# A change to a kernel

A Trainium2 kernel in raw Bass. Each change is traced through the code before it is run; then its result is given, and at the end why.

## The inputs

From the reference program:

~~~python
D_MODEL = 1024
BATCH = 1
SEQ = 256
DEPTH = 1
RET_HEADS = 8
RET_HEAD_DIM = 64
RET_WIDTH = RET_HEADS * RET_HEAD_DIM
RET_CHUNK = 128
MLA_HEADS = 8
MLA_NOPE_DIM = 64
MLA_ROPE_DIM = 32
MLA_V_DIM = 64
MLA_Q_RANK = 256
MLA_KV_RANK = 128
MLA_WIDTH = MLA_HEADS * MLA_V_DIM
MIX_WIDTH = RET_WIDTH + MLA_WIDTH
IN_WIDTH = 4 * RET_WIDTH + MLA_Q_RANK + MLA_KV_RANK + MLA_ROPE_DIM
D_FF = 2816
CONV_WIDTH = 3
Q_BLOCK = 128
ROPE_BASE = 10000.0
EPS = 1e-6
DEPTH_2 = 2
GRID_W = 64
CTX_LEN = 256
LN_EPS = 1e-5
HEAD_DIM = 64
N_HEADS_A = D_MODEL // (2 * HEAD_DIM)
V_DIM = 2 * HEAD_DIM
QK_W = N_HEADS_A * 2 * HEAD_DIM
V_W = N_HEADS_A * V_DIM
ATTN_OUT = V_W
ATTN_SCALE = HEAD_DIM ** -0.5
ROPE_AXIS_PAIRS = HEAD_DIM // 4
CHUNK = 128
SGU_GROUPS = 4
SGU_W = D_MODEL // 2
SGU_GC = SGU_W // SGU_GROUPS
AB_IN = 2 * QK_W + V_W + 2 * SGU_W
AB_OUT = ATTN_OUT + SGU_W
AB_SPLITS = [QK_W, 2 * QK_W, 2 * QK_W + V_W, 2 * QK_W + V_W + SGU_W]
POOL_WINDOWS = (2, 4, 8, 16)
P_HEADS = 8
def setup_inputs(seed=0):
    out = dict(first_inputs(seed))
    for name, value in second_inputs(seed + 1).items():
        if name != "x":
            out[name + "_2"] = value
    return out
def setup_inputs(seed=0):
    import zlib
    import numpy as np
    out = dict(_drawn_inputs(seed))
    spreads = {}
    factors = {'ret_gn_w': 21.324,
     'mla_q_norm_w': 8.0,
     'mla_kv_norm_w': 7.782,
     'ffn_norm_w': 3.328,
     'conv_b': 14.672,
     'ada_b_2': 2.952,
     'diff_lam_2': 5.43,
     'diff_norm_g_2': 21.4,
     'sgu_ln_g_2': 23.136,
     'sgu_ln_b_2': 47.829,
     'sgu_b_2': 7.76,
     'pool_scale_2': 4.804}
    for name, (base, spread) in spreads.items():
        noise = np.random.default_rng([zlib.crc32(name.encode()), seed]).standard_normal(out[name].shape)
        drawn = base * np.exp(spread * noise) if base else spread * noise
        out[name] = __import__('jax').numpy.asarray(drawn.astype(out[name].dtype))
    for name, factor in factors.items():
        out[name] = (out[name] * factor).astype(out[name].dtype)
    return out
~~~

## The kernel

This version passes the check below. Parts that the changes do not touch are left out, as marked.

~~~python
import math
import numpy as np
import concourse.bass as bass
from concourse import mybir
F32 = mybir.dt.float32
F32R = mybir.dt.float32r
F16 = mybir.dt.float16
U32 = mybir.dt.uint32
I32 = mybir.dt.int32
ALU = mybir.AluOpType
ACT = mybir.ActivationFunctionType
AX = mybir.AxisListType.X
SLOTS = 5
ASLOTS = 4
# ... lines 15 to 36 left out
T_IN, T_UQ, T_UKV, T_WO, T_UP, T_DN, T_AB, T_ABO = 0, 8, 10, 23, 31, 75, 97, 129
T_PEER = (141, 431)
T_PIN, T_PG, T_PO, T_END = 413, 421, 423, 703
STAGE = ([(T_IN, "in"), (T_UQ, "lat"), (T_UKV + 1, "in"), (T_WO, "wo"), (T_UP, "up"), (T_DN, "dn"), (T_AB, "ab"), (T_ABO, "abo"),
# ... lines 41 to 45 left out
def in_tile(i, p):
    return T_IN + 4 * i + p + (3 if i >= 2 else 0)
def heads(step, *lags):
    return tuple(step - lag if 0 <= step - lag < 8 else None for lag in lags)
# ... lines 50 to 80 left out
def ada_plan():
# ... lines 82 to 84 left out
    places = [("in", n) for n in (5, 7, 13, 14, 19, 20, 21)] + [("wo", 4)]
    places += [("up", 2 * f) for f in (2, 4, 6, 8, 10, 12, 14, 16, 20, 21)]
    places += [("dn", k) for k in range(20)] + [("dn", 8), ("dn", 16)]
    places.sort(key=lambda s: (("in", "wo", "up", "dn").index(s[0]), s[1]))
    places += [("v", 0, 68 + s + s // 5) for s in range(48)] + [("v", 1, 68 + 2 * s) for s in range(8)]
    for s, slot in enumerate(places):
        if s // 8 == 1:
            put("step0", s, *slot)
            put("step1", s, "up", slot[1] + 2)
        else:
            put("step", s, *slot)
    folds = [("wo_end",), ("up", 37), ("dn", 9), ("dn", 15), ("dn_end",)]
# ... lines 97 to 115 left out
class Plan:
    def __init__(self, nc, A, out):
# ... lines 118 to 123 left out
        self.ring = f("ring", [128, SLOTS, 1024])
# ... lines 125 to 143 left out
        self.aring = a("aring", 2048, [128, ASLOTS, 1024])
# ... lines 145 to 197 left out
        self.S = a("S", 0, [128, 128, 256])
# ... lines 199 to 215 left out
        self.vring = a("vring", 7168, [128, ASLOTS, 1024])
# ... lines 217 to 244 left out
        self.ald = [self.line(f"ada{i}_loaded") for i in range(ASLOTS)]
# ... lines 246 to 338 left out
def pe_fold(q, P, slot):
    for kind, i in ADA_PLAN.get(slot, []):
# ... lines 341 to 344 left out
        q.wait_ge(*P.ada_dve.at(("step", 8 * i + 7)))
# ... lines 346 to 348 left out
        if i == 0:
            q.wait_ge(*P.stage("wo")[2].at(("x1", 0, 1)))
        elif i in (9, 10):
            q.wait_ge(*P.stage("peer0")[2].at(("y", 1, 0)))
        if i in (2, 3):
            q.wait_ge(*P.stage("up")[2].at(("conv", 21)))
# ... lines 355 to 367 left out
    return (P.ada_act if ADA_TASK[i][1] in (2, 5) else P.ada_dve).at(("fold", i))
# ... lines 369 to 371 left out
def pe_in(q, P):
# ... lines 373 to 377 left out
    for i, c in enumerate(IN_CHUNK):
        w = 416 if c == 4 else 512
        for p in range(4):
# ... lines 381 to 400 left out
            elif (i, p) == (1, 3):
                pe_up_latents(q, P)
            elif (i, p) == (2, 2):
                pe_mla_queries(q, P)
            elif (i, p) == (2, 3):
                pe_mla_keys(q, P)
            elif i == 3:
                pe_ret_turn(q, P, p)
            elif (i, p) == (4, 3):
# ... lines 410 to 440 left out
def pe_up_latents(q, P):
# ... lines 442 to 452 left out
    sl = pe_take(q, P, T_UKV)
    for c in range(2):
        for tb in range(2):
# ... lines 456 to 458 left out
            t.then_inc(*pe.mark(("mk", c, tb), *([("used", T_UKV)] if c and tb else [])))
# ... lines 460 to 484 left out
def pe_mla_step(q, P, s):
# ... lines 486 to 497 left out
    if nt is not None:
# ... lines 499 to 502 left out
        elif nt < 6:
# ... lines 504 to 516 left out
def pe_ret_turn(q, P, g):
# ... lines 518 to 521 left out
    elif g == 1:
# ... lines 523 to 558 left out
def pe_mla_out(q, P):
    mdve = P.stage("mla")[2]
    pe = P.stage("wo")[0]
# ... lines 562 to 569 left out
def pe_turns(q, P, pe, banks, src, first, slot=None):
# ... lines 571 to 585 left out
def pe_wo(q, P):
    iact = P.stage("in")[1]
    rdve = P.stage("ret")[2]
    pe, act, dve = P.stage("wo")
    for j, halves in [(j, (0, 1)) for j in range(6)] + [(j, (tb,)) for tb in range(2) for j in (6, 7)]:
        c, p = WO_TILE[j]
        n = T_WO + j
# ... lines 593 to 607 left out
def pe_ret_out(q, P):
    rdve = P.stage("ret")[2]
    pe = P.stage("wo")[0]
# ... lines 611 to 617 left out
def pe_up(q, P):
    wpe, wact, wdve = P.stage("wo")
    pe, act, dve = P.stage("up")
# ... lines 621 to 623 left out
    for f in range(22):
        b = P.ps[f % 4]
        for part in range(2):
            n = T_UP + 2 * f + part
            sl = pe_take(q, P, n)
            if part == 0:
                if f >= 4:
                    q.wait_ge(*dve.at(("conv", f - 4)))
                elif f < 2:
# ... lines 633 to 639 left out
            pe_fold(q, P, ("up", 2 * f + part))
DN_BANK = (4, 5, 6, 0)
def pe_down(q, P):
    udve = P.stage("up")[2]
# ... lines 644 to 687 left out
def ab_bank(P, i, z, tb):
# ... lines 689 to 694 left out
    return fold_out(P, 2) if tb else P.stage("up")[2].at(("conv", 18))
def pe_diff_turn(q, P, name, hf):
# ... lines 697 to 699 left out
    for g in (2 * hf, 2 * hf + 1):
        if name == "QT":
            q.wait_ge(*dve.at(("KTc", g)))
        elif hf == 0:
            q.wait_ge(*bact.at(("turn", 2 * g + (1 if name == "KTc" else 5))))
        elif name == "KTc":
# ... lines 706 to 749 left out
def pe_abo(q, P):
# ... lines 751 to 761 left out
    def tile(c, j, halves=(0, 1)):
        n = T_ABO + 6 * c + j
        sl = pe_take(q, P, n)
        for ks in range(2):
# ... lines 766 to 768 left out
            for tb in halves:
                if k == 0 and tb == 0:
                    q.wait_ge(*dact.at(("x", 15, c)))
                elif k == 0:
# ... lines 773 to 807 left out
def pe_pool(q, P):
# ... lines 809 to 833 left out
    for k in range(8):
# ... lines 835 to 839 left out
        elif k in (4, 6):
# ... lines 841 to 878 left out
def act_hi(q, P, n):
    while P.hi_next <= min(n, T_END - 1):
        m = P.hi_next
        P.hi_next += 1
        w = P.src[m].shape[1]
        if m == 0:
            for z in range(2):
                c = slice(512 * z, 512 * z + 512)
                q.wait_ge(*P.line(f"first{z}_loaded").at("first"))
                q.activation(P.spl[:, 0, c], P.ring[:, 0, c], ACT.Copy).then_inc(
                    *P.hi.mark(("first", z), *([0] if z else [])))
            continue
        q.wait_ge(*P.ld[m % SLOTS].at(m))
        if m >= SLOTS:
            q.wait_ge(*P.used(m - SLOTS))
        q.activation(P.spl[:, m % SLOTS, 0:w], P.ring[:, m % SLOTS, 0:w], ACT.Copy).then_inc(*P.hi.mark(m))
def act_gates(q, P, slot):
    for kind, i in ADA_PLAN.get(slot, []):
        l, qn = ADA_TASK[i if kind == "fold" else 0]
        if kind != "fold" or qn not in (2, 5):
            continue
        j = 2 * l + (qn == 5)
        row = P.ada(i)[3][0:1, :]
        banks = [P.ps[b] for b in FOLD_BANK[i]]
        if j:
            q.wait_ge(*P.line(f"gate{j - 1}_stored").at("row"))
        for n in range(2):
            q.wait_ge(*P.ada_pe.at(("gate", i, n)))
            q.activation(row[:, n * 512:(n + 1) * 512], banks[n][0:1, :], ACT.Copy).then_inc(
                *P.ada_act.mark(("row", i, n), *([("fold", i)] if n else [])))
        q.wait_ge(*P.ada_act.at(("row", i, 1)))
        q.dma_start(P.gsc[j:j + 1, :], row).then_inc(*P.line(f"gate{j}_stored").mark("row", by=16))
def act_row(q, P, name, dst, r, w=1024):
    q.dma_start(dst, P.A["rows"][r:r + 1, 0:w].to_broadcast([128, w])).then_inc(
        *P.line(f"{name}_loaded").mark(name, by=16))
def act_ln_rows(q, P, key, l, j):
    gb, lg, lb, yy = P.ln[key]
    r = 2 * l + j
    q.wait_ge(*P.line(f"gate{r}_stored").at("row"))
    q.dma_start(gb[:, :], P.gsc[r:r + 1, :].to_broadcast([128, 1024])).then_inc(
        *P.line(f"{key}_gb_loaded").mark(f"{key}_gb", by=16))
    act_row(q, P, f"{key}_lg", lg[:, :], 1 + 2 * r)
    act_row(q, P, f"{key}_lb", lb[:, :], 2 + 2 * r)
def act_ready_sqrt(q, P, i):
    q.wait_ge(*P.set_dve.at("eps"))
    q.activation(P.none[:, i:i + 1], P.eps1[:, 0:1], ACT.Sqrt).then_inc(*P.line("none").mark())
def act_in(q, P):
    A = P.A
    pe, act, dve = P.stage("in")
    q.dma_start(P.cols[:, 0:NCOLS], A["cols"]).then_inc(*P.line("cols_loaded").mark("cols", by=16))
    q.dma_start(P.posi[:, :], A["pos"]).then_inc(*P.line("pos_loaded").mark("pos", by=16))
    q.dma_start(P.invf[:, :], A["invf"]).then_inc(*P.line("invf_loaded").mark("invf", by=16))
    q.wait_ge(*P.line("cols_loaded").at("cols"))
    q.activation(P.sc_, P.cols[:, COLS["c"]:COLS["c"] + 16], ACT.Silu).then_inc(*act.mark("silu"))
    for k in range(8):
        if k % 2 == 0:
            q.wait_ge(*P.line(f"xT{k // 2}_loaded").at("xT"))
        q.activation(P.hT[:, 0, k, :], P.xTf[:, k, :], ACT.Copy, scale=P.wcol("attn", k)).then_inc(*act.mark(("hT", k)))
        if k in (1, 3, 7):
            act_hi(q, P, (0, 1, 1, 2)[k // 2])
    q.dma_start(P.xr[:, :, :], A["x"].rearrange("(t p) d -> p t d", p=128)).then_inc(
        *P.line("x_loaded").mark("x", by=16))
    for i in range(5):
        for p in range(4):
            n = in_tile(i, p)
            act_hi(q, P, ahead(n))
            if n == 2:
                act_ready_sqrt(q, P, 7)
                act_hi(q, P, 5)
                act_rows(q, P)
            elif n == 3:
                q.wait_ge(*dve.at("ms1"))
                q.activation(P.ss1, P.ss1, ACT.Sqrt).then_inc(*act.mark("sd1"))
                q.wait_ge(*dve.at("rs1"))
            elif (i, p) == (1, 1):
                act_latents(q, P)
            elif (i, p) == (1, 2):
                q.wait_ge(*dve.at("ang"))
                q.activation(P.cs[:, 1, :, :], P.cs[:, 2, :, :], ACT.Sin).then_inc(*act.mark("sin"))
                q.wait_ge(*dve.at("angabs"))
                kk = P.tmpR[:, 0, 0:64].rearrange("p (t f) -> p t f", t=2)
                q.wait_ge(*P.set_dve.at("eps"))
                q.activation(P.cs[:, 0, :, :], kk, ACT.Sin, scale=-1.0, bias=P.eps1[:, 2:3]).then_inc(*act.mark("cos"))
                q.dma_start(P.amask[:, :], A["amask"]).then_inc(*P.line("amask_loaded").mark("amask", by=16))
            elif (i, p) in ((2, 1), (3, 0)):
                r = i - 2
                q.dma_start(P.rmask[:, 4 * r:4 * r + 4, :], A["rmask"][:, 4 * r:4 * r + 4, :]).then_inc(
                    *P.line(f"rmask{r}_loaded").mark("rmask", by=16))
            elif (i, p) == (2, 3):
                act_mla_turned(q, P, "mqT", P.mqT)
            if i == 3:
                q.wait_ge(*P.stage("ret")[0].at(("qkT", p)))
                q.activation(P.qkT[:, 2 * p:2 * p + 2, :].rearrange("p k t -> p (k t)"), P.ps[1][:, :],
# ... lines 972 to 978 stand in the diff
                act_up_latents(q, P)
            elif (i, p) == (2, 3):
                act_mla_turned(q, P, "mkT", P.mkT)
            for s in MLA_STEPS.get((i, p), ()):
                act_mla_turned_back(q, P, s)
            for s in MLA_STEPS.get((i, p), ()):
                act_mla_exp(q, P, s)
            if (i, p) == (4, 1):
                q.activation(P.none[:, 6:7], P.eps1[:, 0:1], ACT.Silu).then_inc(*P.line("none").mark())
def act_rows(q, P):
    act = P.stage("in")[1]
    q.wait_ge(*P.line("x_loaded").at("x"))
    junk = P.ro[:, :, :].rearrange("p t n -> p (t n)")
    for tb in range(2):
        q.activation(junk, P.xr[:, tb, :], ACT.Square, accum_out=P.ss1[:, tb:tb + 1]).then_inc(*act.mark(("sq1", tb)))
        if tb == 0:
            q.wait_ge(*act.at(("sq1", 0)))
def act_in_out(q, P, i, tb):
    pe, act, dve = P.stage("in")
    c, rs = IN_CHUNK[i], P.rs1[:, tb:tb + 1]
    w = 416 if c == 4 else 512
    b = P.ps[2 * (i % 2) + tb][:, 0:w]
    q.wait_ge(*pe.at(("k", i, 7, tb)))
    if c == 3:
        q.activation(P.mixed[:, tb, 0:512], b, ACT.Silu, scale=rs).then_inc(*act.mark(("ev", i, tb)))
    else:
        q.activation(P.P5[:, tb, c * 512:c * 512 + w], b, ACT.Copy, scale=rs).then_inc(*act.mark(("ev", i, tb)))
def act_latents(q, P):
    iact = P.stage("in")[1]
    pe, act, dve = P.stage("lat")
    junk = P.ro[:, :, :].rearrange("p t n -> p (t n)")
    q.wait_ge(*iact.at(("ev", 0, 1)))
    for ss, a, b, name in ((P.ss2, 2048, 2304, "2"), (P.ss3, 2304, 2432, "3")):
        for tb in range(2):
            if (name, tb) != ("2", 0):
                q.wait_ge(*act.now())
            q.activation(junk[:, 0:b - a], P.P5[:, tb, a:b], ACT.Square, accum_out=ss[:, tb:tb + 1]).then_inc(
                *act.mark(("sq" + name, tb)))
    for k in range(3):
        q.wait_ge(*pe.at(("cT", k // 2)))
        q.activation(P.cT[:, 0, k, :], P.ps[4 + k // 2][:, k % 2 * 256:k % 2 * 256 + 256], ACT.Copy,
                     scale=P.wcol("qn", k) if k < 2 else P.wcol("kvn")).then_inc(*act.mark(("cT", k)))
    for ss, name in ((P.ss2, "2"), (P.ss3, "3")):
        q.wait_ge(*dve.at("ms" + name))
        q.activation(ss, ss, ACT.Sqrt).then_inc(*act.mark("sd" + name))
def act_up_latents(q, P):
    pe, act, dve = P.stage("lat")
    act_hi(q, P, T_UKV + 1)
    q.wait_ge(*dve.at("rs2"))
    for i, (lo, hi) in enumerate(((0, 480), (480, 768))):
        for tb in range(2):
            q.wait_ge(*pe.at(("mq", i, tb)))
            q.activation(P.mq[:, tb, lo // 96:hi // 96, :].rearrange("p h d -> p (h d)"),
                         P.ps[4 + 2 * i + tb][:, 0:hi - lo], ACT.Copy, scale=P.rs2[:, tb:tb + 1]).then_inc(
                *act.mark(("mq", i, tb)))
    act_hi(q, P, T_UKV + 2)
    q.wait_ge(*dve.at("rs3"))
    for c in range(2):
        for tb in range(2):
            q.wait_ge(*pe.at(("mk", c, tb)))
            v = P.ps[4 + 2 * c + tb][:, :].rearrange("p (h d) -> p h d", d=128)
            q.activation(P.mk[:, tb, 4 * c:4 * c + 4, 0:64], v[:, :, 0:64], ACT.Copy,
                         scale=P.rs3[:, tb:tb + 1]).then_inc(*act.mark(("mk", c, tb)))
            q.activation(P.mv[:, tb, c * 256:(c + 1) * 256].rearrange("p (h d) -> p h d", d=64), v[:, :, 64:128],
                         ACT.Copy, scale=P.rs3[:, tb:tb + 1]).then_inc(*act.mark(("mv", c, tb)))
def act_mla_turned(q, P, name, dst):
    pe, act, dve = P.stage("mla")
    for g in range(4):
        q.wait_ge(*pe.at((name, g)))
        q.activation(dst[0:96, 2 * g:2 * g + 2, :].rearrange("p k t -> p (k t)"), P.ps[4 + g][0:96, :],
                     ACT.Copy).then_inc(*act.mark((name, g)))
def act_mla_turned_back(q, P, s):
    pe, act, dve = P.stage("mla")
    nt = heads(s, 2)[0]
    if nt is not None:
        q.wait_ge(*pe.at(("turn", nt)))
        if nt >= 2:
            q.wait_ge(*pe.at(("o", nt - 2)))
        q.activation(P.sT[:, nt % 2, :], P.ps[nt % 2 if nt < 6 else 4 + nt % 2][:, 0:384], ACT.Copy).then_inc(
            *act.mark(("pT", nt)))
def act_mla_exp(q, P, s):
    pe, act, dve = P.stage("mla")
    n = heads(s, 0)[0]
    if n is not None:
# ... lines 1063 to 1066 left out
        for t, (a, b) in enumerate(((0, 128), (128, 384))):
            q.activation(e[:, a:b], e[:, a:b], ACT.Exp, bias=mx[:, n, t:t + 1],
                         accum_out=rsu[:, n, t:t + 1]).then_inc(*act.mark(*([("x", n)] if t else [])))
def act_wo(q, P):
    rdve = P.stage("ret")[2]
    pe, act, dve = P.stage("wo")
# ... lines 1073 to 1093 left out
    act_hi(q, P, T_WO + 3)
# ... lines 1095 to 1097 left out
    act_hi(q, P, T_WO + 4)
    q.wait_ge(*rdve.at(("gnb", 1)))
    q.activation(P.vr, P.vr, ACT.Sqrt).then_inc(*ract.mark("gnsd"))
    act_hi(q, P, T_WO + 6)
    turned(0)
    turned(1)
    act_hi(q, P, T_UP)
    squares(0, 0)
    squares(0, 1)
    for tb in range(2):
# ... lines 1108 to 1110 left out
        q.activation(half(P.hn, tb, 0), half(P.xr, tb, 0), ACT.Copy, scale=P.rs4[:, tb:tb + 1]).then_inc(
            *P.line("up_act").mark(("hn", tb, 0)))
        if tb == 0:
            act_hi(q, P, T_UP + 1)
# ... lines 1115 to 1118 left out
def act_consts_ab(q, P):
    A = P.A
    q.wait_ge(*P.stage("wo")[0].at(("turn", 1)))
# ... lines 1122 to 1129 left out
def act_up(q, P):
    wdve = P.stage("wo")[2]
    pe, act, dve = P.stage("up")
# ... lines 1133 to 1138 left out
    act_hi(q, P, T_UP + 1)
    for n in range(24):
        f = n - 1
        if n < 23:
            act_hi(q, P, T_UP + 2 * n + 2)
# ... lines 1144 to 1146 left out
        if 0 <= f < 22:
            q.wait_ge(*pe.at(("used", T_UP + 2 * f + 1)))
            if f >= 2:
                q.wait_ge(*dve.at(("prod", f - 2)))
            for part in range(2):
                ff = f + 22 * part
                q.activation(P.cv[:, f % 2, part * 256:part * 256 + 256],
                             P.ps[f % 4][:, part * 256:part * 256 + 256], ACT.Identity,
                             scale=P.wcol("cw", 88 + ff), bias=P.wcol("cb", ff)).then_inc(
                    *act.mark(*([("ev", f)] if part else [])))
        if n < 22:
            act_hi(q, P, T_UP + 2 * n + 3)
# ... lines 1159 to 1163 left out
def act_down(q, P):
    pe, act, dve = P.stage("dn")
    for k in range(20):
        act_hi(q, P, T_DN + k + 2 + (k == 19))
        act_gates(q, P, ("dn", k))
        if 4 <= k < 20 and k % 2 == 0:
# ... lines 1170 to 1174 left out
            q.activation(x, x, ACT.Identity, scale=P.adx[:, 1, j:j + 1], bias=P.adx[:, 0, j:j + 1]).then_inc(
# ... lines 1176 to 1179 left out
    for tb in range(2):
# ... lines 1181 to 1186 left out
        q.activation(half(P.xr, tb, 0), half(P.xr, tb, 0), ACT.Copy, scale=P.rs5[:, tb:tb + 1]).then_inc(
            *act.mark(("xn", tb, 0)))
        if tb == 0:
            act_hi(q, P, T_AB + 1)
            q.dma_start(P.lamr[:, 0:256], P.A["lam"].to_broadcast([128, 256])).then_inc(
                *P.line("lam_loaded").mark("lam", by=16))
def act_turned(q, pe, act, ps, tmp, scale, shift):
    for k in range(8):
        if k % 2 == 0:
            q.wait_ge(*pe.at(("turn", k // 2)))
        q.activation(tmp[:, k // 2, k % 2 * 256:k % 2 * 256 + 256], ps[k // 2][:, k % 2 * 256:k % 2 * 256 + 256],
                     ACT.Identity, scale=scale[:, k:k + 1], bias=shift[:, k:k + 1]).then_inc(*act.mark(("turn", k)))
def act_ab(q, P):
# ... lines 1200 to 1203 left out
    act_hi(q, P, T_AB + 1)
    for i, c in enumerate(AB_CHUNK):
        for p in range(4):
            act_hi(q, P, T_AB + 4 * i + p + 2)
# ... lines 1208 to 1219 left out
            elif (i, p) == (6, 1):
                q.wait_ge(*pe.at(("c", 5, 1, 1, 7)))
                act_ln_rows(q, P, "abo", 0, 0)
            elif (i, p) == (7, 1):
# ... lines 1224 to 1227 left out
            if p == 3:
                for tb in range(2):
                    if c < 2:
                        d, f = P.Q[:, tb, c * 512:(c + 1) * 512], ACT.Copy
                    elif c < 4:
                        d, f = P.K[:, tb, (c - 2) * 512:(c - 1) * 512], ACT.Copy
                    elif c < 6:
# ... lines 1235 to 1243 left out
def act_diff_step(q, P, s):
    pe, act, dve = P.stage("da")
    n, nm, nt, nv = ab_step(s)
    if n is not None:
        for m in range(2):
# ... lines 1249 to 1251 left out
            q.activation(P.ex(n, m), P.ps[4 + m][:, :], ACT.Exp, bias=P.nm[:, 2 * n + m:2 * n + m + 1],
# ... lines 1253 to 1269 left out
def act_ln(q, P, key, act, dve, first):
    yy = P.ln[key][3][:, :].rearrange("p (t n) -> p t n", t=2)
    act_ready_sqrt(q, P, ("abo", "peer0", "pool", "peer1").index(key) + 2)
    for tb in range(2):
        v = P.lag[:, 2 * tb + 1:2 * tb + 2]
        q.wait_ge(*dve.at(("var", tb)))
        q.activation(v, v, ACT.Sqrt, bias=P.eps1[:, 1:2]).then_inc(*act.mark(("sd", tb)))
        q.wait_ge(*dve.at(("nb", tb)))
        q.activation(half(P.xr, tb, 1), half(yy, tb, 1), ACT.Identity, scale=v, bias=P.lnb[:, tb:tb + 1]).then_inc(
            *act.mark(("ln", tb, 1)))
        if tb == 0:
            act_hi(q, P, first + 1)
def ln_out(act, dve, tb, c):
    return (act if c else dve).at(("ln", tb, c))
def act_abo(q, P):
    pe, act, dve = P.stage("abo")
    def turned(*groups):
        for g in groups:
# ... lines 1288 to 1291 left out
            elif j == 0:
# ... lines 1293 to 1298 left out
    act_hi(q, P, T_ABO + 2)
# ... lines 1300 to 1303 left out
    act_hi(q, P, T_ABO + 3)
# ... lines 1305 to 1307 left out
    act_hi(q, P, T_ABO + 5)
    turned(2, 3)
    act_hi(q, P, T_ABO + 12)
    act_ln(q, P, "abo", act, dve, T_PEER[0])
def act_peer(q, P, l):
    T = T_PEER[l]
    before = P.stage(("abo", "pool")[l])
# ... lines 1315 to 1319 left out
    act_hi(q, P, T + 2)
# ... lines 1321 to 1325 left out
    for f in range(16):
        act_hi(q, P, T + f + 2)
# ... lines 1328 to 1336 left out
    for p in range(32):
        act_hi(q, P, T + 16 + 2 * p + 2)
        if p:
            act_u2(q, P, l, p - 1)
        act_hi(q, P, T + 16 + 2 * p + 3)
# ... lines 1342 to 1347 left out
    for g in range(32):
        act_hi(q, P, T + 16 + 66 + 2 * g)
# ... lines 1350 to 1355 left out
        if g:
            act_hi(q, P, T + 16 + 67 + 2 * g)
        act_u(q, P, l, 31 + g)
    for j in range(128):
# ... lines 1360 to 1364 left out
        act_hi(q, P, T + 144 + min(j + 2, 128 if l == 0 else 127))
# ... lines 1366 to 1374 left out
    else:
        act_ready_sqrt(q, P, 5)
        for tb in (1, 0):
            v = P.lag[:, 2 * tb + 1:2 * tb + 2]
            q.wait_ge(*dve.at(("var", tb)))
            q.activation(v, v, ACT.Sqrt, bias=P.eps1[:, 1:2]).then_inc(*act.mark(("sd", tb)))
def act_u2(q, P, l, p):
# ... lines 1382 to 1386 left out
    elif p == 32:
# ... lines 1388 to 1401 left out
def act_pool(q, P):
# ... lines 1403 to 1410 left out
    for c in range(2):
        for p in range(4):
            act_hi(q, P, T_PIN + 4 * c + p + 2)
# ... lines 1414 to 1416 left out
    act_hi(q, P, T_PO)
    for g in range(4):
# ... lines 1419 to 1423 left out
        if g % 2:
            act_hi(q, P, T_PG + g // 2 + 2)
    act_hi(q, P, T_PO + 8)
# ... lines 1427 to 1441 left out
def dve_ada(q, P, slot):
    for kind, i in ADA_PLAN.get(slot, []):
        if kind != "fold":
            task, k = i // 8, i % 8
            ring, acc, abr, row = P.ada(task)
            q.wait_ge(*P.ald[i % ASLOTS].at(i))
            if i == 0:
                q.wait_ge(*P.stage("in")[1].at("silu"))
            if k == 0:
                q.wait_ge(*P.abl[task % 2].at(task))
                if task:
                    q.wait_ge(*P.ada_pe.at(("fold", ada_reads(task))))
            for z in {"step0": (0,), "step1": (1,)}.get(kind, (0, 1) if ada_two(task) else (0,)):
                if i:
                    q.wait_ge(*P.ada_dve.at(("acc", z, i - 1)))
                a = acc[:, z if ada_two(task) else ada_half(task), :]
                q.scalar_tensor_tensor(
                    out=a, in0=ring[:, i % ASLOTS, :], scalar=P.sc_[:, 8 * z + k:8 * z + k + 1],
                    in1=abr[:, task % 2, :] if k == 0 else a, op0=ALU.mult, op1=ALU.add).then_inc(
                    *P.ada_dve.mark(("acc", z, i), *([] if kind == "step0" else [("acc", 1, i), ("step", i)])))
    if slot[0] not in ("v", "up", "dn"):
        dve_ada_cols(q, P, slot)
def dve_ada_cols(q, P, slot):
    for kind, i in ADA_PLAN.get(slot, []):
        if kind == "fold" and ADA_TASK[i][1] not in (2, 5):
            l, qn = ADA_TASK[i]
            nz = 2 if ada_two(i) else 1
            for z in range(nz):
                q.wait_ge(*P.ada_pe.at(("cols", i, nz - 1)))
                q.tensor_scalar(P.adx[:, qn, :] if z else P.adc[:, l, {0: 0, 1: 1, 3: 2, 4: 3}[qn], :],
                                P.ps[FOLD_BANK[i][0]][:, FOLD_AT[i] + 8 * z:FOLD_AT[i] + 8 * z + 8], 1.0 if qn in (1, 4) else 0.0,
                                None, ALU.add).then_inc(
                    *P.ada_dve.mark(("cols", i, z), *([("fold", i)] if z == nz - 1 else [])))
def dve_rope(q, L, dst, x, hf, cosA, sinA, scr, event):
    heads = x.shape[1]
    cb = bc(cosA.unsqueeze(1), [128, heads, hf])
    sb = bc(sinA.unsqueeze(1), [128, heads, hf])
    t1, t2, t3, t4 = (s[:, 0:heads * hf].rearrange("p (h f) -> p h f", f=hf) for s in scr)
    x1, x2 = x[:, :, 0:hf], x[:, :, hf:2 * hf]
    q.wait_ge(*L.now())
    q.tensor_tensor(t1, x1, cb, ALU.mult).then_inc(*L.mark())
    q.tensor_tensor(t2, x2, sb, ALU.mult).then_inc(*L.mark())
    q.tensor_tensor(t3, x1, sb, ALU.mult).then_inc(*L.mark())
    q.tensor_tensor(t4, x2, cb, ALU.mult).then_inc(*L.mark())
    q.wait_ge(*L.now())
    q.tensor_tensor(dst[:, :, 0:hf], t1, t2, ALU.subtract).then_inc(*L.mark())
    q.tensor_tensor(dst[:, :, hf:2 * hf], t3, t4, ALU.add).then_inc(*L.mark(event))
def dve_rstd(q, L, act, ss, rs, n, sums, name):
    q.wait_ge(*act.at(sums))
    q.tensor_scalar(ss, ss, 1.0 / n, EPS, ALU.mult, ALU.add).then_inc(*L.mark("ms" + name))
    q.wait_ge(*act.at("sd" + name))
    q.reciprocal(rs, ss).then_inc(*L.mark("rs" + name))
def dve_rstd2(q, L, act, ss, rs, n, tb, name):
    w = rs[:, tb:tb + 1]
    q.wait_ge(*act.at(("sq", 1, tb)))
    q.tensor_tensor(w, ss[:, tb:tb + 1], ss[:, 2 + tb:3 + tb], ALU.add).then_inc(*L.mark())
    q.wait_ge(*L.now())
    q.tensor_scalar(w, w, 1.0 / n, EPS, ALU.mult, ALU.add).then_inc(*L.mark(("ms" + name, tb)))
    q.wait_ge(*act.at(("sd" + name, tb)))
    q.reciprocal(w, w).then_inc(*L.mark(("rs" + name, tb)))
def split_lo(q, L, dst, x, scale, *event):
    if scale is None:
        q.tensor_tensor(dst[1], x, dst[0].bitcast(F32), ALU.subtract).then_inc(*L.mark(*event))
    else:
        q.scalar_tensor_tensor(out=dst[1], in0=x, scalar=scale, in1=dst[0].bitcast(F32), op0=ALU.mult,
                               op1=ALU.subtract).then_inc(*L.mark(*event))
def dve_in(q, P):
    pe, act, dve = P.stage("in")
    for i, v in enumerate((EPS, LN_EPS, math.pi / 2, 0.0)):
        q.memset(P.eps1[:, i:i + 1], v).then_inc(*P.set_dve.mark(*(["eps"] if i == 3 else [])))
    q.wait_ge(*P.set_pool.at("iota"))
    q.tensor_copy(P.iot16[:, :], P.iot[:, :]).then_inc(*P.set_dve.mark("iot16"))
    q.wait_ge(*P.line("cols_loaded").at("cols"))
    for k in range(8):
        q.wait_ge(*act.at(("hT", k)))
        split_lo(q, dve, (P.hT[:, 0, k, :], P.hT[:, 1, k, :]), P.xTf[:, k, :], P.wcol("attn", k), ("hT", k))
        if k in (1, 3):
            dve_lo(q, P, k // 2)
    dve_lo(q, P, 2)
    for i in range(5):
        for p in range(4):
            n = in_tile(i, p)
# ... lines 1524 to 1529 stand in the diff
                dve_mla_max(q, P, s)
            if (i, p) == (4, 2):
                dve_mla_out(q, P)
            dve_ada(q, P, ("in", n))
            for s in RET_STEPS.get((i, p), ()):
                dve_ret_mask(q, P, s)
                if s in (5, 6):
                    dve_mixed_lo(q, P, s - 3)
            if n == 3:
                dve_rstd(q, dve, act, P.ss1, P.rs1, 1024, ("sq1", 1), "1")
            elif (i, p) == (1, 1):
                dve_latents(q, P)
            elif (i, p) == (1, 2):
                q.wait_ge(*act.at("cos"))
# ... lines 1544 to 1552 stand in the diff
                x = P.mq[:, p, :, 64:96]
                dve_rope(q, dve, x, x, 16, P.cs[:, 0, p, 0:32:2], P.cs[:, 1, p, 0:32:2],
                         [P.tmpR[:, 2, j * 128:(j + 1) * 128] for j in range(4)], ("mqr", p))
def dve_angles(q, P):
    dve = P.stage("in")[2]
    ang = P.cs[:, 2, :, :]
    kk = P.tmpR[:, 0, 0:64].rearrange("p (t f) -> p t f", t=2)
    q.wait_ge(*P.line("pos_loaded").at("pos"))
    q.tensor_copy(P.posf, P.posi[:, :]).then_inc(*dve.mark())
    q.wait_ge(*P.line("invf_loaded").at("invf"))
    for tb in range(2):
        q.wait_ge(*dve.now())
        q.tensor_scalar(ang[:, tb, :], P.invf[:, :], P.posf[:, tb:tb + 1], None, ALU.mult).then_inc(*dve.mark())
    q.wait_ge(*dve.now())
    q.tensor_scalar(kk, ang, 1.0 / TWO_PI, MAGIC, ALU.mult, ALU.add).then_inc(*dve.mark())
    q.wait_ge(*dve.now())
    q.tensor_scalar(kk, kk, MAGIC, None, ALU.subtract).then_inc(*dve.mark())
    for v in (C1, C2, C3):
        q.wait_ge(*dve.now())
        q.scalar_tensor_tensor(out=ang, in0=kk, scalar=-v, in1=ang, op0=ALU.mult, op1=ALU.add).then_inc(*dve.mark())
    q.wait_ge(*dve.now())
    q.tensor_scalar(ang, ang, 3.1415925, -3.1415925, ALU.min, ALU.max).then_inc(*dve.mark("ang"))
    q.wait_ge(*dve.now())
    q.scalar_tensor_tensor(out=kk, in0=ang, scalar=-1.0, in1=ang, op0=ALU.mult, op1=ALU.max).then_inc(
        *dve.mark("angabs"))
def dve_ret_rope(q, P, z, tb):
    act, dve = P.stage("in")[1:]
    q.wait_ge(*act.at(("ev", 1 + z, tb)))
    v = P.P5[:, tb, 512 * z:512 * z + 512].rearrange("p (h d) -> p h d", d=64)
    dve_rope(q, dve, v, v, 32, P.cs[:, 0, tb, :], P.cs[:, 1, tb, :], [P.tmpR[:, j, 0:256] for j in range(4)],
             ("rope", z, tb))
def dve_key_rope(q, P, tb):
    dve = P.stage("in")[2]
    kpe = P.tmpR[:, 3, 256:288].rearrange("p (a b) -> p a b", b=32)
    dve_rope(q, dve, kpe, P.P5[:, tb, 2432:2464].rearrange("p (a b) -> p a b", b=32), 16, P.cs[:, 0, tb, 0:32:2],
             P.cs[:, 1, tb, 0:32:2], [P.tmpR[:, 3, j * 16:(j + 1) * 16] for j in range(4)], ("kpe", tb))
    q.wait_ge(*dve.now())
    q.tensor_copy(P.mk[:, tb, :, 64:96], bc(kpe, [128, 8, 32])).then_inc(*dve.mark(("mkr", tb)))
def dve_latents(q, P):
    pe, act, dve = P.stage("lat")
    for ss, n, name in ((P.ss2, 256, "2"), (P.ss3, 128, "3")):
        q.wait_ge(*act.at(("sq" + name, 1)))
        q.tensor_scalar(ss, ss, 1.0 / n, EPS, ALU.mult, ALU.add).then_inc(*dve.mark("ms" + name))
    for k in range(3):
        q.wait_ge(*act.at(("cT", max(k, 1))))
        split_lo(q, dve, (P.cT[:, 0, k, :], P.cT[:, 1, k, :]), P.ps[4 + k // 2][:, k % 2 * 256:k % 2 * 256 + 256],
                 P.wcol("qn", k) if k < 2 else P.wcol("kvn"), ("cT", k))
    for ss, rs, name in ((P.ss2, P.rs2, "2"), (P.ss3, P.rs3, "3")):
        q.wait_ge(*act.at("sd" + name))
        q.reciprocal(rs, ss).then_inc(*dve.mark("rs" + name))
def dve_mla_max(q, P, s):
    n = heads(s, 0)[0]
    if n is None:
        return
    pe, act, dve = P.stage("mla")
    mx = P.mx.rearrange("p (h t) -> p h t", t=2)
    e = P.esb[:, n % 3, :]
    q.wait_ge(*pe.at(("s", n)))
    if n == 0:
        q.wait_ge(*P.line("amask_loaded").at("amask"))
    elif n >= 3:
        q.wait_ge(*pe.at(("turn", n - 3)))
    q.scalar_tensor_tensor(out=e, in0=P.ps[4 + n % 2][:, 0:384], scalar=MSC, in1=P.amask[:, :], op0=ALU.mult,
                           op1=ALU.add).then_inc(*dve.mark(("esb", n)))
    q.wait_ge(*dve.now())
    for t, (a, b) in enumerate(((0, 128), (128, 384))):
        q.tensor_reduce(mx[:, n, t:t + 1], e[:, a:b], AX, ALU.max, negate=True).then_inc(
            *dve.mark(*([("mx", n)] if t else [])))
def dve_mla_out(q, P):
    pe, act, dve = P.stage("mla")
    q.wait_ge(*act.at(("x", 7)))
    q.reciprocal(P.rsu, P.rsu).then_inc(*dve.mark())
    q.wait_ge(*dve.now())
    r3 = P.rsu.rearrange("p (h t) -> p h t", t=2)
    q.wait_ge(*pe.at(("o", 7)))
    for tb in range(2):
        q.tensor_tensor(P.mixed[:, tb, 512:1024].rearrange("p (h d) -> p h d", d=64),
                        P.ps[6 + tb][:, :].rearrange("p (h d) -> p h d", d=64), bc(r3[:, :, tb:tb + 1], [128, 8, 64]),
                        ALU.mult).then_inc(*dve.mark(("mix", tb)))
def dve_ret_mask(q, P, s):
# ... lines 1633 to 1675 left out
def dve_mixed_lo(q, P, g):
    pe, act, dve = P.stage("wo")
# ... lines 1678 to 1684 left out
def dve_wo(q, P):
    pe, act, dve = P.stage("wo")
# ... lines 1687 to 1691 left out
    dve_lo(q, P, T_WO + 3)
# ... lines 1693 to 1695 left out
    dve_lo(q, P, T_WO + 4)
    dve_ret_out(q, P)
    dve_lo(q, P, T_WO + 6)
    dve_mixed_lo(q, P, 0)
    dve_mixed_lo(q, P, 1)
    dve_ada(q, P, ("wo", 4))
    dve_lo(q, P, T_WO + 7)
# ... lines 1703 to 1705 left out
    dve_lo(q, P, T_UP)
# ... lines 1707 to 1712 left out
def dve_up(q, P):
    pe, act, dve = P.stage("up")
    dve_lo(q, P, T_UP + 1)
# ... lines 1716 to 1720 left out
    for n in range(24):
        f = n - 1
        if n < 23:
            dve_lo(q, P, T_UP + 2 * n + 2)
# ... lines 1725 to 1737 left out
        if n < 22:
            dve_lo(q, P, T_UP + 2 * n + 3)
            for part in range(2):
                dve_ada(q, P, ("up", 2 * n + part))
                dve_ada_cols(q, P, ("up", 2 * n + part - 3))
# ... lines 1743 to 1781 left out
def dve_ab(q, P):
# ... lines 1783 to 1809 left out
    for i, c in enumerate(AB_CHUNK):
        for p in range(4):
# ... lines 1812 to 1837 left out
            elif (i, p) == (1, 3):
# ... lines 1839 to 1848 left out
            elif (i, p) == (6, 0):
# ... lines 1850 to 2015 left out
def dve_splits(q, P, tmp, act, dve, n=None):
# ... lines 2017 to 2028 left out
def dve_modulated(q, P, key, pe, act, dve, n=None):
# ... lines 2030 to 2145 left out
def dve_lo(q, P, upto=None):
    while upto is None or P.lo_next <= upto:
        n = P.lo_next
        P.lo_next += 1
        if n == 0:
            for z in range(2):
                c = slice(512 * z, 512 * z + 512)
                q.wait_ge(*P.hi.at(("first", z)))
                q.tensor_tensor(P.low[:, 0, c], P.ring[:, 0, c], P.spl[:, 0, c].bitcast(F32),
                                ALU.subtract).then_inc(*P.lo_dve.mark(("first", z), *([0] if z else [])))
        elif lo_on_dve(n):
            w = P.src[n].shape[1]
            q.wait_ge(*P.hi.at(n))
            q.tensor_tensor(P.low[:, n % SLOTS, 0:w], P.ring[:, n % SLOTS, 0:w],
                            P.spl[:, n % SLOTS, 0:w].bitcast(F32), ALU.subtract).then_inc(*P.lo_dve.mark(n))
            dve_sums(q, P, n)
            if upto is None:
                return
# ... lines 2164 to 2178 left out
    P.sum_next[l] = p + 1
# ... lines 2180 to 2310 left out
def pe_peer(q, P, l):
# ... lines 2312 to 2320 left out
    for f in range(16):
# ... lines 2322 to 2325 left out
        elif f == 2:
            q.wait_ge(*act.at(("turn", 7)))
        elif f % 2 == 0:
# ... lines 2329 to 2366 left out
def pe_u(q, P, l, p):
# ... lines 2368 to 2370 left out
    elif p:
# ... lines 2372 to 2386 left out
    else:
        q.wait_ge(*dve.at(("gm", half_, r - 2) if r >= 2 else ("gm", 0, 30 + r)))
    q.wait_ge(*dve.at(("gab", half_, r)))
    for g in (2 * r, 2 * r + 1):
        for u in range(4):
            o = g % 2 * 256 + u * 64
            for j in range(2):
                t = q.matmul(b[:, o:o + 64], P.Ab[:, r % 2, g % 2 * 4 + u, :], P.Bb[:, r % 2, j, g % 2 * 4 + u, :], start=j == 0, stop=j == 1)
        t.then_inc(*pe.mark(("scat", half_, g)))
def pe_v(q, P, l, j, halves=(0, 1), chunks=(0, 1)):
    pe, act, dve = P.stage(f"peer{l}")
    n = T_PEER[l] + 144 + j
    sl = pe_take(q, P, n)
    q.wait_ge(*dve.at(("ws", j)))
    for tb in halves:
        for c in chunks:
            if j == 0:
                q.wait_ge(*dve.at(("us", 61 + tb)))
            t = mm3(q, P.ps[4 + 2 * tb + c][:, :], cut(both(P.Ws[:, j % 3, :, :]), lambda v: v[:, tb * 128:(tb + 1) * 128]),
                    cut(sl, lambda v: v[:, c * 512:(c + 1) * 512]), j == 0, j == 127)
        if tb and c:
            t.then_inc(*pe.mark(("used", n), ("v", j), *([("y", 1, 1)] if j == 127 else [])))
        elif j == 127:
            t.then_inc(*pe.mark(*[("y", tb, c) for c in chunks]))
def pe_program(q, P):
    pe_in(q, P)
    pe_wo(q, P)
    pe_up(q, P)
    pe_down(q, P)
    pe_ab(q, P)
    pe_abo(q, P)
    pe_peer(q, P, 0)
    pe_pool(q, P)
    pe_peer(q, P, 1)
def pool_program(q, P):
    c = P.set_pool
    q.memset(P.ident[:, :], 0.0).then_inc(*c.mark())
    q.memset(P.ones[:, :], 1.0).then_inc(*c.mark("ones"))
    q.wait_ge(*c.now())
    q.affine_select(out=P.ident[:, :], in_=P.ident[:, :], compare_op=ALU.not_equal, fill=1.0, base=0,
                    pattern=[[-1, 128]], channel_multiplier=1).then_inc(*c.mark("ident"))
    q.iota(P.iot[:, :], pattern=[[1, 128]], base=0, channel_multiplier=0,
           allow_small_or_imprecise_dtypes=True).then_inc(*c.mark("iota"))
    q.memset(P.abr[:, :, :], 0.0).then_inc(*c.mark("abr0"))
    for n in range(T_END):
        for l in range(2):
            if n == T_PEER[l] + 208:
                q.wait_ge(*P.stage(f"peer{l}")[2].at(("ws", 63)))
                q.memset(P.vbr[:, :, :], 0.0).then_inc(*c.mark(("vbr0", l)))
        if lo_on_dve(n):
            continue
        w = P.src[n].shape[1]
        q.wait_ge(*P.hi.at(n))
        q.tensor_tensor(P.low[:, n % SLOTS, 0:w], P.ring[:, n % SLOTS, 0:w],
                        P.spl[:, n % SLOTS, 0:w].bitcast(F32), ALU.subtract).then_inc(*P.lo_pool.mark(n))
def sp_load(q, P, n):
    w = P.src[n].shape[1]
    if n == 0:
        for z in range(2):
            c = slice(512 * z, 512 * z + 512)
            q.dma_start(P.ring[:, 0, c], P.src[0][:, c]).then_inc(*P.line(f"first{z}_loaded").mark("first", by=16))
        return
    if n >= SLOTS:
        q.wait_ge(*P.used(n - SLOTS))
    q.dma_start(P.ring[:, n % SLOTS, 0:w], P.src[n]).then_inc(*P.ld[n % SLOTS].mark(n, by=16))
def sp_ada(q, P, s):
    l, qn = ADA_TASK[s // 8]
    k = s % 8
    if s in (40, 88):
        q.wait_ge(*P.stage(f"peer{(s - 40) // 48}")[2].at(("ws", 63)))
    if s >= ASLOTS:
        q.wait_ge(*P.ada_dve.at(("step", s - ASLOTS)))
    q.dma_start(P.ada(s // 8)[0][:, s % ASLOTS, :],
                P.A["ada_w"][l, k * 128:(k + 1) * 128, qn * 1024:(qn + 1) * 1024]).then_inc(
        *P.ald[s % ASLOTS].mark(s, by=16))
def sp_ada_bias(q, P, i):
    l, qn = ADA_TASK[i]
    if i >= 2:
        q.wait_ge(*P.ada_dve.at(("step", 8 * (i - 2))))
    if i in (0, 5, 11):
# ... lines 2467 to 2476 stand in the diff
    for slot, here in ADA_PLAN.items():
        for kind, s in here:
            if kind in ("step", "step1"):
                n = T_PEER[slot[1]] + 144 + slot[2] + 5 if slot[0] == "v" else ADA_AFTER[slot[0]](slot[1])
                if s + ASLOTS < 96 and (s + ASLOTS < 40 or s >= 40) and (s + ASLOTS < 88 or s >= 88):
                    after.setdefault(n, []).append(("step", s + ASLOTS))
                i = s // 8 + 2
                if s % 8 == 0 and i < 12 and i not in (5, 6, 11):
                    after.setdefault(n, []).append(("bias", i))
    return after
def sp_program(q, P):
    xT = P.A["xT"].rearrange("(k p) t -> p k t", p=128)
    for n in range(4):
        q.dma_start(P.xTf[:, 2 * n:2 * n + 2, :], xT[:, 2 * n:2 * n + 2, :]).then_inc(
            *P.line(f"xT{n}_loaded").mark("xT", by=16))
        sp_load(q, P, n)
    ada = sp_ada_slots()
    for n in range(4, T_END):
        for l in range(2):
            if n == T_PEER[l] + 11:
                for tb in range(2):
                    for c in range(2):
                        q.wait_ge(*P.stage(f"peer{l}")[2].at(("xw", tb, c)))
                q.dma_start(P.xsc[l, :, :], P.xr[:, :, :].rearrange("p t n -> p (t n)")).then_inc(
                    *P.line("x_saved").mark(l, by=16))
            elif n == T_PEER[l] + 244:
                q.wait_ge(*P.stage(f"peer{l}")[2].at(("ws", 63)))
                q.wait_ge(*P.line("x_saved").at(l))
                q.dma_start(P.xr[:, :, :].rearrange("p t n -> p (t n)"), P.xsc[l, :, :]).then_inc(
                    *P.line("x_back").mark(l, by=16))
        sp_load(q, P, n)
        for kind, i in ada.get(n, []):
            (sp_ada if kind == "step" else sp_ada_bias)(q, P, i)
    o = P.out.rearrange("(t p) d -> p t d", p=128)
    for tb in (1, 0):
        for c in range(2):
            w = slice(c * 512, (c + 1) * 512)
            q.wait_ge(*P.line("end_dve").at(("out", tb, c)))
            q.dma_start(o[:, tb, w], P.xr[:, tb, w]).then_inc(*P.stored.mark(("out", tb, c), by=16))
    q.wait_ge(*P.stored.now())
def programs(P, pe, act, dve, pool, sp):
    P.begin()
    pe_program(pe, P)
    act_program(act, P)
    dve_program(dve, P)
    pool_program(pool, P)
    sp_program(sp, P)
def build(nc, A, out):
    P = Plan(nc, A, out)
    t = Tally()
    programs(P, t, t, t, t, t)
    for x in P.lines.values():
        x.strict = True
    programs(P, nc.tensor, nc.scalar, nc.vector, nc.gpsimd, nc.sync)
def _shape_constants():
    f = np.float32
    inv = (np.float32(10000.0) ** (-np.arange(0, 64, 2, dtype=f) / f(64))).astype(f)
    lg = np.log1p(-np.power(2.0, -5.0 - np.arange(8, dtype=np.float64)))
    j = np.arange(128)[:, None]
    i = np.arange(256)[None, :]
    m = np.zeros((128, 8, 384), f)
    for h in range(8):
        for lo, jb, ii in ((0, 0, i), (256, 1, i[:, 128:])):
            d = ii - (j + 128 * jb)
            v = np.where(d >= 0, np.exp(lg[h] * np.maximum(d, 0)), 0.0) * 0.125
            m[:, h, lo:lo + v.shape[1]] = v
    am = np.zeros((128, 384), f)
    q = np.arange(128)[:, None]
    am[:, 0:128] = np.where(np.arange(128)[None, :] <= q, 0.0, NEG)
    am[:, 128:384] = np.where(np.arange(256)[None, :] <= q + 128, 0.0, NEG)
    row = np.repeat(np.arange(4, dtype=f), 64)
    col = np.tile(np.arange(64, dtype=f), 4)
    inv2 = (np.float32(10000.0) ** (-np.arange(16, dtype=f) / f(16))).astype(f)
    ang = np.concatenate([row[:, None] * inv2, col[:, None] * inv2], -1).astype(f)
    c, s = np.cos(ang).astype(f), np.sin(ang).astype(f)
    tab = np.stack([c * f(0.125), s * f(0.125), c, s]).reshape(4, 2, 128, 32).transpose(2, 0, 1, 3)
    pm = np.zeros((4, 256, 256), f)
    for g, w in enumerate((2, 4, 8, 16)):
        for p in range(256):
            lo, hi = max(p - w // 2, 0), min(p + w - w // 2, 256)
# ... lines 2557 to 2581 left out
    I = {k: _np.asarray(v) for k, v in inputs.items()}
# ... lines 2583 to 2634 left out
~~~

## The check

Each version is built for the chip and then run in the instruction-level simulator with its race detector on. The run must end, and the outputs must be finite and agree with the reference within bounds. A version can fail by a data race, a semaphore race, a deadlock, NaN or inf, wrong values, a read of memory that it has not written, or a refusal by the build. The simulator fills memory that was never written with NaN and refuses most reads of bytes that still belong to an earlier tile. The race detector takes semaphore waits and drains, with what follows from them, as order. Queue order serves between TensorE's matmuls and transposes, except in the row-tile case below; on another engine it does not order a compute instruction's write after an earlier compute instruction's read, whatever the distance. It also counts as data races, when nothing orders them, two engines on one PSUM bank and 32-partition quadrant, reads included; two matmuls from different row tiles of one tiling mode into one bank and quadrant; and two Pool instructions in which different Q7 cores both read or both write the same 16 partitions, the cores being counted from each operand's start partition. A wait on an engine's compute instruction covers its earlier compute instructions. Most reads of SBUF or PSUM bytes last written under another tensor's name are refused, padding included.

## Change 1, to the kernel above

~~~diff
--- before.py
+++ after.py
@@ -972,7 +972,7 @@
                              ACT.Copy).then_inc(*act.mark(("qkT", p)))
             if p == 3:
                 if i == 1:
-                    act_hi(q, P, T_UKV)
+                    act_hi(q, P, T_UKV + 1)
                 for tb in range(2):
                     act_in_out(q, P, i, tb)
             if (i, p) == (1, 3):
@@ -1524,6 +1524,8 @@
             dve_lo(q, P, ahead(n))
             if n == 1:
                 dve_angles(q, P)
+            elif n == 7:
+                dve_lo(q, P, T_UKV + 1)
             if i == 3 and p < 2:
                 dve_ret_rope(q, P, 1, p)
             for s in MLA_STEPS.get((i, p), ()):
@@ -1544,9 +1546,9 @@
                 for tb in range(2):
                     dve_key_rope(q, P, tb)
             elif (i, p) == (1, 3):
+                dve_lo(q, P, T_UKV + 2)
                 for tb in range(2):
                     dve_ret_rope(q, P, 0, tb)
-                dve_lo(q, P, T_UKV + 2)
             elif i == 2 and p < 2:
                 if p == 0:
                     q.wait_ge(*P.stage("lat")[1].at(("mq", 1, 1)))
@@ -2467,10 +2469,11 @@
         q.wait_ge(*P.set_pool.at("abr0" if i == 0 else ("vbr0", i // 6)))
     q.dma_start(P.ada(i)[2][0:1, i % 2, :], P.A["ada_b"][l:l + 1, qn * 1024:(qn + 1) * 1024]).then_inc(
         *P.abl[i % 2].mark(i, by=16))
-ADA_AFTER = {"in": lambda n: T_IN + n + 5, "wo": lambda n: T_WO + n + 5, "up": lambda n: T_UP + n + 5,
+ADA_AFTER = {"in": lambda n: T_IN + n + 7, "wo": lambda n: T_WO + n + 5, "up": lambda n: T_UP + n + 5,
              "dn": lambda n: T_DN + n + 5}
 def sp_ada_slots():
-    after = {5: [("bias", 0), ("bias", 1)] + [("step", s) for s in range(ASLOTS)]}
+    after = {6: [("bias", 0), ("bias", 1), ("step", 0)], 8: [("step", 1)], 9: [("step", 2)], 10: [("step", 3)],
+             11: [("step", 4)]}
     for l, s0 in enumerate((40, 88)):
         after[T_PEER[l] + 144 + 67] = [("bias", s0 // 8)] + [("bias", 6)] * (l == 0) + [
             ("step", s) for s in range(s0, s0 + ASLOTS)]
~~~

### Trace

1. The hunks in order.
   - ACT at (1,3): `act_hi` target rises from T_UKV=10 to 11 (`spl`, ring slot 11%5=1).
   - DVE at n=7: a new `dve_lo(11)`, which writes `low` slot 1 if tile 11 belongs to DVE.
   - DVE at (1,3): `dve_lo(12)` moves ahead of the two `dve_ret_rope` calls (slot 2).
   - `ADA_AFTER["in"]` changes from n+5 to n+7.
   - The initial ada loads move from SP slot 5 to 6, 8, 9, 10 and 11, and now name steps 0 to 4 (`aring`, `ald[0..3]`).

2. ACT side. Could `act_hi(11)` block? It needs ld(11) and `used(6)`. SP issues tile 11 after `used(6)`; steps 0 to 3 have no DVE wait, since s < ASLOTS. PE uses tile 6 at (1,2), before tile 7, and its low half was made earlier. ACT is at n=7 and has already passed the sine and cosine work. `act_in_out` then follows. This drains.

3. DVE at n=7. `dve_lo(11)` waits `hi.at(11)`, and ACT waited `used(6)` before marking it, so overwriting slot 1 of `low` is covered through that chain. Does ACT need anything later from DVE before hi(11)? `act_latents` needs ms2 and ms3, both marked by DVE at (1,1); "ang" and "angabs" come at n=1. Closed.

4. DVE at (1,3). `dve_lo(12)` waits hi(12), which ACT issues in `act_up_latents` after rs2 and the four mq evacuations. rs2 was marked at (1,1), and the mq matmuls need cT and tiles 8 and 9, whose halves precede 12. Does anything there need `("rope", 0, tb)`? None of the printed ACT lines do; PE's first lines of `pe_up_latents` are left out. Load 12 waits `used(7)`, which follows the ordinary tile 7 matmuls. No printed cycle.

5. First ada loads. DVE uses step 0 at in 5, step 1 at in 7, step 2 at in 13 and step 3 at in 14. SP issues step 0 after load 6 (`used(1)`) and step 1 after load 8 (`used(3)`). PE tiles 1 and 3 come before DVE's ada work at 5 and 7, so these waits can be met. Biases 0 and 1 go at 6, before step 0 is read.

6. The rest of the table, by hand. The sorted places give s=0→("in",5), 1→7, 2→13, 3→14, 4→19, 5→20, 6→21 and 7→("wo",4). The loop appends `("step", s + ASLOTS)` at n+7:
   - s=0 puts step 4 and bias 2 at 12.
   - s=1 puts step 5 at 14.
   - s=2 puts step 6 at 20.
   - s=3 puts step 7 at 21.
   - s=4 puts step 8 at 26.
   
   The guard `s + ASLOTS < 40` holds for s=0, so nothing skips it.

7. The initial dictionary already holds `11: [("step", 4)]`. Is step 4 therefore loaded twice? `after.setdefault(12, []).append(("step", 4))` goes under another key and removes nothing. Before the change the initial list ended at step 3, and step 4 came only from s=0. Now it is issued after tile 11 and again after tile 12.

8. What the two loads do. Both have s%4=0, so both write `aring[:, 0, :]`, 128 × 1024 floats, and both add 16 to `ald[0]`. Each waits only `ada_dve.at(("step", 0))`. Between them stand load 12 and its wait `used(7)`, a PE matmul event that says nothing about the first ada DMA. No wait on `ald[0]` lies on SP's path; DVE's wait for step 4 is at in 19, much later. The Trainium skill's DMA page says that two DMAs through the same engine or queue are not ordered in their writes, and that only the full completion semaphore orders them. So two writes to the same bytes are unordered.

9. The semaphore. Step 0 brings it to 16, the two step 4 loads to 32 and 48, and step 8 to 64. The body of `mark` is left out, so `at(4)` may be 32 or 48. At 32, increments from both in-flight DMAs could satisfy the wait; at 48 the read is covered, yet the write pair remains unordered. Whether `mark` rejects a repeated event is not printed.

10. Later steps keep their order: step 6 at 20 waits step 2, done at in 13; step 7 at 21 waits step 3; step 8 at 26 waits step 4 at in 19. No deadlock appears.

11. Weighing. The earlier-split work is covered by its waits. The duplicated step 4 load is certain on every schedule: two unordered DMA writes of `aring` slot 0. The data race is the expected first failure; a refusal of the repeated mark or a semaphore race are lesser possibilities.

Verdict before the run: it fails with a data race (chance of passing: 6 in 100).

### Result

The version failed with a data race.

~~~text
RaceCondition: Single-core race (core 0)
WRITE(aring_65) without proper synchronization with prior op WRITE(aring_65) that updates s_ada0_loaded to 32, but this WRITE only waited on s_ada0_loaded >= 16. Both are SDMA packets (numbered per (queue, engine) ring, over the whole run, in the order their producers registered them): prior is packets on HWDGE queue of SP (qSPDynamicHW) engines 0,1,2,3,4,5,6,7,8,9,10,11,12,13,14,15 (#23 on engine 0); current is packets on HWDGE queue of SP (qSPDynamicHW) engines 0,1,2,3,4,5,6,7,8,9,10,11,12,13,14,15 (#25 on engine 0): same ring (engine 0), but no packet from #23 up to (not including) #25 carr [cut]
Prior Instruction I-25419 :  SP DMACopy wait:S[s_ada_dve]>=2 out=[dt.float32@aring_65_set:[[4096, 128], [1, 1024]]] in=[dt.float32@in_ada_w_set+3145728:[[6144, 128], [1, 1024]]] queue=qSPDynamicHW mode=Copy oob_is_err=True cce_op=AluOpType.bypass single_packet=False ant_dge_precooked=True  update:S[s_ada0_loaded]+=16
Current Instruction I-25423 :  SP DMACopy wait:S[s_ada_dve]>=2 out=[dt.float32@aring_65_set:[[4096, 128], [1, 1024]]] in=[dt.float32@in_ada_w_set+3145728:[[6144, 128], [1, 1024]]] queue=qSPDynamicHW mode=Copy oob_is_err=True cce_op=AluOpType.bypass single_packet=False ant_dge_precooked=True  update:S[s_ada0_loaded]+=16
~~~

## Trying a fix

Steps 7 and 8 found it: I-25419 and I-25423 both load step 4 (3145728 = 4 × 128 × 6144) and wait only `s_ada_dve` >= 2, which is step 0. The message is cut after "carr". Key 11 must go; the loop already issues step 4.

~~~diff
--- before.py
+++ after.py
@@ -2473,6 +2473,5 @@
              "dn": lambda n: T_DN + n + 5}
 def sp_ada_slots():
-    after = {6: [("bias", 0), ("bias", 1), ("step", 0)], 8: [("step", 1)], 9: [("step", 2)], 10: [("step", 3)],
-             11: [("step", 4)]}
+    after = {6: [("bias", 0), ("bias", 1), ("step", 0)], 8: [("step", 1)], 9: [("step", 2)], 10: [("step", 3)]}
     for l, s0 in enumerate((40, 88)):
         after[T_PEER[l] + 144 + 67] = [("bias", s0 // 8)] + [("bias", 6)] * (l == 0) + [
~~~

Each step is now issued once: 0 to 3 after tiles 6, 8, 9 and 10, then 4 to 7 after 12, 14, 20 and 21, each waiting the DVE step four earlier. `ald[0]` gains 16 per use. The later loads and the earlier splits close no printed cycle. The remaining risk is a fault that the first one hid, in the earlier `dve_lo` calls, whose PE counterparts and `ahead` are not printed. Chance of passing: 87 in 100.

The patched version passed the check.

The run confirms that one load of step 4 is enough and that the moved splits and the n+7 schedule pass with it; it tested none of those hunks alone, and the patched version was not run on a chip. The patch cures the fault and adds no wait. It gives up the issue of step 4 after tile 11. Key 11 did not have to go: the loop in `sp_ada_slots` could instead skip step 4 and keep that entry, which was not run.

## Why change 1 failed

The message names two unsynchronized writes of one slot, and the Trainium skill's DMA page gives the rule: a DMA's write is not ordered after an earlier DMA's write by the queue they share, and the order that a kernel author has is a wait for the full completion semaphore. Before the change the start list ended with `range(ASLOTS)`, at step 3, and the loop's `("step", s + ASLOTS)` began at step 4, so the two never overlapped.

Harm on a chip is not run and not settled. Both DMAs write identical bytes, so their order alone changes nothing. If DVE's wait is 32, mixed increments from both could release it before all data has landed; at 48 both are covered. The body of `mark` is left out.

The trace in hindsight. The forecast of a data race was right, and steps 7 and 8 decided it. Step 4 left PE's first lines of `pe_up_latents` open, and step 9 left `mark` open. The pass of the patched version, which keeps the moved splits and the n+7 schedule, settles the doubts of steps 2 to 4 about blocking in the simulator. The first run reached the race detector, so the build did not refuse the repeated mark. Whether the duplicate's event stands at 32 or 48 stays open. The semaphore doubt of step 9 goes with the duplicate, so the patched version does not have it.

To carry over. When a hand-written start list is combined with a generated load schedule, enumerate both and check that each load appears once; a repeat puts two DMA writes on one slot, and they race unless the second is ordered after the first one's completion. Here each had only the old reader's wait before it.
